# A change to a kernel

A Trainium2 kernel in raw Bass for eight cores. Each change is traced through the code before it is run; then its result is given, and at the end why.

## The inputs

From the reference program:

~~~python
D_MODEL = 1024
BATCH = 8
SEQ = 4096
DEPTH = 1
MLA_HEADS = 8
MLA_NOPE_DIM = 64
MLA_ROPE_DIM = 32
MLA_V_DIM = 64
MLA_Q_RANK = 384
MLA_KV_RANK = 256
MLA_QK_DIM = MLA_NOPE_DIM + MLA_ROPE_DIM
RET_HEADS = 4
RET_QK_DIM = 64
RET_V_DIM = 128
CHUNK = 128
Q_BLOCK = 128
MLA_WIDTH = MLA_HEADS * MLA_V_DIM
RET_WIDTH = RET_HEADS * RET_V_DIM
D_MIX = MLA_WIDTH + RET_WIDTH
IN_SPLITS = (MLA_Q_RANK, MLA_KV_RANK, MLA_ROPE_DIM,
             RET_HEADS * RET_QK_DIM, RET_HEADS * RET_QK_DIM, RET_WIDTH, RET_WIDTH)
IN_COLS = sum(IN_SPLITS)
D_FF = ((8 * D_MODEL + 3 * 256 - 1) // (3 * 256)) * 256
ROPE_BASE = 10000.0
EPS = 1e-6
kernel_name = "hybrid_mla_retention_sandwich_adaln"
def setup_inputs(seed: int = 0) -> dict:
    key = jax.random.key(seed)
    ks = jax.random.split(key, 24)
    L = DEPTH
    nrm = lambda k, shape, fan_in: jax.random.normal(k, shape, jnp.float32) * fan_in ** -0.5
    gain = lambda k, n: 1.0 + 0.05 * jax.random.normal(k, (L, n), jnp.float32)
    return {
        "x": jax.random.normal(ks[0], (BATCH, SEQ, D_MODEL), jnp.float32),
        "c": jax.random.normal(ks[1], (BATCH, D_MODEL), jnp.float32),
        "positions": (jax.random.randint(ks[2], (BATCH, 1), 0, 512, jnp.int32)
                      + jnp.arange(SEQ, dtype=jnp.int32)[None, :]),
        "w_ada": 0.5 * nrm(ks[3], (L, D_MODEL, 6 * D_MODEL), D_MODEL),
        "b_ada": 0.01 * jax.random.normal(ks[4], (L, 6 * D_MODEL), jnp.float32),
        "pre_norm_mix": gain(ks[5], D_MODEL),
        "w_in": nrm(ks[6], (L, D_MODEL, IN_COLS), D_MODEL),
        "q_a_norm": gain(ks[7], MLA_Q_RANK),
        "w_q_b": nrm(ks[8], (L, MLA_Q_RANK, MLA_HEADS * MLA_QK_DIM), MLA_Q_RANK),
        "kv_a_norm": gain(ks[9], MLA_KV_RANK),
        "w_kv_b": nrm(ks[10], (L, MLA_KV_RANK, MLA_HEADS * (MLA_NOPE_DIM + MLA_V_DIM)), MLA_KV_RANK),
        "mla_out_norm": gain(ks[11], MLA_WIDTH),
        "ret_gn_gain": gain(ks[12], RET_WIDTH),
        "w_out": nrm(ks[13], (L, D_MIX, D_MODEL), D_MIX),
        "post_norm_mix": gain(ks[14], D_MODEL),
        "pre_norm_ffn": gain(ks[15], D_MODEL),
        "w_gate": nrm(ks[16], (L, D_MODEL, D_FF), D_MODEL),
        "w_up": nrm(ks[17], (L, D_MODEL, D_FF), D_MODEL),
        "w_down": nrm(ks[18], (L, D_FF, D_MODEL), D_FF),
        "post_norm_ffn": gain(ks[19], D_MODEL),
    }
~~~

## The kernel

This version passes the check below. Parts that the changes do not touch are left out, as marked.

~~~python
import contextlib
import numpy as np
import concourse.bass as bass
import concourse.mybir as mybir
from concourse.bass_utils import run_bass_kernel_spmd
F32 = mybir.dt.float32
BF16 = mybir.dt.bfloat16
I32 = mybir.dt.int32
AF = mybir.ActivationFunctionType
ALU = mybir.AluOpType
T = 4096
D = 1024
NSB = 8
NTB = 32
DFF = 2816
NJ = 22
NZ = 2208
EPS = 1e-6
PI = float(np.pi)
TURN = 6.283185
SCALE = float(96 ** -0.5)
BASE = 16512
MAGIC = 12582912.0
GROUPS = [(0, 384), (384, 288), (672, 512), (1184, 512), (1696, 512)]
FCUTS = [(i * 512, 512) for i in range(5)] + [(2560, 256)]
ORDER = [7, 6, 5, 4, 3, 2, 1, 0]
ADA_AT = {5: 6, 8: 7, 11: 8, 14: 9, 16: 4, 18: 5, 20: 10, 22: 11}
def bcast(v, dims):
    return bass.AP(v.tensor, v.offset, [list(v.ap[0])] + [list(d) for d in dims])
def sm(m, name, i=None):
    a, n = {"gpre1": (0, 8), "gpre2": (8, 8), "qg": (16, 3), "kvg": (19, 2), "og": (21, 8), "bada": (29, 48), "dec": (77, 2), "epw": (79, 4)}[name]
    return m.smallc[:, a:a + n] if i is None else m.smallc[:, a + i:a + i + 1]
SHARED = {
# ... lines 34 to 39 left out
HOME = {n: k for k, v in SHARED.items() for n in v}
class Sig:
    def __init__(self, sem, name, known):
        self.sem, self.name, self.known = sem, name, known
        self.n = 0
        self.counts = {}
    def up(self, name, key, by):
        self.n += by
        assert (name, key) not in self.counts, (name, key)
        self.counts[name, key] = self.n
        return self.sem, by
class Port:
    def __init__(self, sig, name):
        self.sig, self.name = sig, name
    def up(self, key, by=1):
        return self.sig.up(self.name, key, by)
    def at(self, key):
        return self.sig.sem, 1 if self.sig.known is None else self.sig.known[self.name, key]
class Sigs:
    def __init__(self, nc, ctx, counts):
        self.nc, self.ctx, self.known = nc, ctx, counts
        self.sigs = {}
    def __getitem__(self, name):
        home = HOME.get(name, name)
        if home not in self.sigs:
            self.sigs[home] = Sig(self.ctx.enter_context(self.nc.semaphore(home)), home, None if self.known is None else self.known[home])
        return Port(self.sigs[home], name)
    def counts(self):
        return {k: s.counts for k, s in self.sigs.items()}
class Eng:
    def __init__(self, e):
        self.e = e
        self.passed = {}
    def wait_ge(self, sem, n):
        if self.passed.get(sem.name, 0) < n:
            self.passed[sem.name] = n
            self.e.wait_ge(sem, n)
    def matmul(self, out, lhsT, rhs, start, stop, **kw):
        return self.e.matmul(out, lhsT=lhsT, rhs=rhs, start=start, stop=stop, **kw)
    def transpose(self, out, in_, identity):
        return self.e.transpose(out=out, in_=in_, identity=identity)
    def act(self, out, in_, func, **kw):
        return self.e.activation(out=out, in_=in_, func=func, **kw)
    def tt(self, out, a, b, op):
        return self.e.tensor_tensor(out=out, in0=a, in1=b, op=op)
    def ts(self, out, a, s1, op0, s2=None, op1=None):
        if s2 is None:
            return self.e.tensor_scalar(out=out, in0=a, scalar1=s1, scalar2=None, op0=op0)
        return self.e.tensor_scalar(out=out, in0=a, scalar1=s1, scalar2=s2, op0=op0, op1=op1)
    def stt(self, out, a, s, b, op0, op1):
        return self.e.scalar_tensor_tensor(out=out, in0=a, scalar=s, in1=b, op0=op0, op1=op1)
    def cp(self, out, in_):
        return self.e.tensor_copy(out=out, in_=in_)
    def memset(self, ap, v):
        return self.e.memset(ap, v)
    def bn_stats(self, out, in_):
        return self.e.bn_stats(out=out, in_=in_)
    def bn_aggr(self, out, in_):
        return self.e.bn_aggr(out=out, in_=in_)
    def reciprocal(self, out, in_):
        return self.e.reciprocal(out=out, in_=in_)
    def dma(self, out, in_):
        return self.e.dma_start(out=out, in_=in_)
    def dmat(self, out, in_):
        return self.e.dma_start_transpose(out=out, in_=in_)
class Mem:
    def __init__(self, nc, psum):
# ... lines 107 to 110 left out
        self.PB = [p.bitcast(BF16) for p in self.PS]
        K = 1024
        sb = self.sb
        self.at = 0
        c = self.small
        self.identb = c("identb", 128, BF16)
# ... lines 117 to 127 left out
        self.yss, self.yrs = (c(n, 4, F32) for n in ("yss", "yrs"))
# ... lines 129 to 135 left out
        KB, VB, E, Z = 8 * K, 72 * K, 105 * K, 120 * K
# ... lines 137 to 160 left out
        R = Z + 52 * K
# ... lines 162 to 176 left out
        X = VB + 24 * K
        def ring(m, name, at, ex, cols, dt, size):
            return [sb(name, at + i * size if i < m else ex + (i - m) * size, cols, dt) for i in range(4)]
# ... lines 180 to 188 left out
        self.Sf = sb("Sf", R + 25 * K, 256, F32)
        self.Sbf = [sb("Sbf", R + 26 * K + i * 512, 256, BF16) for i in range(2)]
        self.yn = sb("yn", R + 27 * K, 512, F32)
        self.yo = [sb("yo", R + 17 * K + i * K, 512, BF16) for i in range(2)]
        self.Wv = sb("Wv", R + 31 * K, 1024, BF16)
        self.bs = [sb("bs", R + 29 * K + i * 96, 24, F32) for i in range(2)]
        self.jk = sb("jk", R + 34 * K + 512, 384, BF16)
        self.kp1 = sb("kp1", off + 28 * K, 32, F32)
        self.kp2 = sb("kp2", off + 28 * K + 128, 32, F32)
        self.Wvf = self.x[3]
        self.wst = [self.x[0], self.x[1], self.x[2]]
        self.wkst = self.x[3]
        self.ckTb = [sb("ckTb", E + i * 2 * K, 1024, BF16) for i in range(6)]
        self.cqTb = sb("cqTb", E + 12 * K, 1536, BF16)
        self.yg = [sb("yg", o, 512, BF16) for o in (Z + 8 * K, Z + 9 * K, 2048, 3072)]
        self.ynb = [sb("ynb", Z + 10 * K + i * K, 512, BF16) for i in range(2)]
        self.Cq = sb("Cq", Z + 12 * K, 512, F32)
        self.Sq = sb("Sq", Z + 14 * K, 512, F32)
        self.wost = [sb("wost", o, 512, F32) for o in (Z + 16 * K, R + 32 * K)]
        self.mixt = [sb("mixt", o, 512, F32) for o in (Z + 16 * K, R + 32 * K)]
        self.Q = [sb("Q", Z + 18 * K + i * 8 * K, 4096, BF16) for i in range(2)]
        self.Wq = sb("Wq", Z + 34 * K, 3072, BF16)
        self.Wk = sb("Wk", Z + 40 * K, 1024, BF16)
        self.qp = [sb("qp", Z + 42 * K + i * K, 512, BF16) for i in range(2)]
        self.qt = [sb("qt", Z + 44 * K + i * 2 * K, 512, F32) for i in range(2)]
        self.PT = [sb("PT", o, 1024, BF16) for o in (Z + 48 * K, Z + 50 * K, R, R + 2 * K, R + 4 * K, R + 6 * K)]
        self.Wo = [sb("Wo", R + 8 * K + i * 2 * K, 1024, BF16) for i in range(8)]
        self.Y = [sb("Y", o, 2048, F32) for o in (R + 24 * K, Z)]
        self.yT = [sb("yT", VB + 7 * 4224 + i * 2 * K, 1024, BF16) for i in range(2)]
        self.xt3 = [sb("xt3", KB + 56 * K + i * 4 * K, D, F32) for i in range(2)]
        self.bst = [sb("bst", R + 34 * K + i * 64, 12, F32) for i in range(2)]
        self.ybs = sb("ybs", R + 34 * K + 128, 24, F32)
        self.yba = sb("yba", R + 34 * K + 256, 8, F32)
        v = [VB + i * 4224 for i in range(8)]
        k = [KB + i * 8 * K for i in range(8)]
        self.Wg = [sb("Wg", o, 4096 if i < 5 else 2048, BF16) for i, o in enumerate((k[6], k[4], k[2], Z + 34 * K, Z + 18 * K, E + 8 * K))]
        self.Wu = [sb("Wu", o, 4096 if i < 5 else 2048, BF16) for i, o in enumerate((k[5], k[3], k[1], E, k[0], v[2]))]
        self.Wd = [sb("Wd", o, 4096 if i < 5 else 2048, BF16) for i, o in enumerate((R + 8 * K, R + 16 * K, Z + 26 * K, Z + 8 * K, k[7], Z + 44 * K))]
        self.h2T = [sb("h2T", o, 4096, BF16) for o in (v[4], Z)]
        self.h1T = [sb("h1T", o + i * K, 512, BF16) for o, n in ((Z + 48 * K, 12), (R + 24 * K, 8), (Z + 42 * K, 2)) for i in range(n)]
        self.xa = sb("xa", v[3], D, F32)
        self.xn2 = [sb("xn2", o, D, BF16) for o in (v[6], v[6] + 2 * K)]
        self.xb = [sb("xb", v[i], D, F32) for i in range(2)]
        self.t4 = sb("t4", v[7], D, F32)
        self.sgt = [sb("sgt", E + 12 * K + i * K, 512, BF16) for i in range(2)]
        self.G2b = sb("G2b", 4096, D, F32)
    def small(self, name, cols, dt):
        self.at += 32 * (-(-cols * (2 if dt == BF16 else 4) // 32))
        return self.sb(name, self.at - 32 * (-(-cols * (2 if dt == BF16 else 4) // 32)), cols, dt)
    def sb(self, name, off, cols, dt):
        self.n += 1
        assert off + cols * (2 if dt == BF16 else 4) <= 212800, (name, off)
        return self.nc.alloc_sbuf_tensor_at(f"{name}_{self.n}", [128, cols], dt, offset=BASE + off)[:, :]
    def rg(self, lst, m, tb):
        return lst[tb] if tb < 4 else lst[tb % m]
def p_plan():
# ... lines 245 to 250 left out
    for t in range(4, NTB):
# ... lines 252 to 257 left out
        if t == 27:
            p.append(("bwl",))
        p += [("bws", i) for i in {28: (0, 1), 29: (2, 3), 30: (4,)}.get(t, ())]
        p += [("z", t, 3)] + hs[4:6]
        if t + 5 < NTB:
# ... lines 263 to 268 left out
class Ring:
    def __init__(self, banks, free):
        self.banks, self.free, self.n = banks, free, 0
    def take(self, sig, key):
        b = self.banks[self.n % len(self.banks)]
        self.n += 1
        was = []
        for x in b if isinstance(b, tuple) else (b,):
            if x in self.free:
                was.append(self.free[x])
            self.free[x] = sig, key
        return b, was
class Take:
    def __init__(self, sig, key):
        self.sig, self.key = sig, key
def short(si):
    return si >= 5
def copied(si):
    return not short(si + 1)
def qn_sig(s, pair):
    return "qn_act" if (s, pair) == (7, 0) or short(ORDER.index(s) - 1) and s < 7 else "qn"
def kg_sig(pair, t):
    return "kg_act" if pair == 0 and t % 2 == 0 else "kg_dve"
def yT_sig(si):
    return "yT_act" if short(si + 1) and si < 7 else "yT"
def score_items():
    out = []
    for si, s in enumerate(ORDER):
        for h in range(8):
            k = 4 * s
            if short(si):
                it = [((0, kb, 0),) for kb in range(k + 1)] + [((0, k + 1, 128), (384, k + 3, 384)), ((0, k + 2, 256),)]
            else:
                it = [((0, kb, 0), (512, kb + 1, 0)) for kb in range(0, k, 2)]
                it += [((0, k, 0), (512, k + 1, 128)), ((0, k + 2, 256), (256, k + 3, 384))]
            out += [(si, h, parts, n == 0, n == len(it) - 1) for n, parts in enumerate(it)]
    return out
ITEMS = score_items()
LAST = [max(i for i, x in enumerate(ITEMS) if x[0] == si) for si in range(NSB)]
LAG = 3
def cost(u):
    return {"kg": 512, "qn": 512, "qpe": 512, "oproj": 512, "opre": 1024}.get(u[0], 0)
def pieces(u, n, take):
    return [u + (c, n, take if c == 0 else None) for c in range(n)]
def outproj(si):
    def half(j, hf):
        t = Take("mixc" if copied(si) else "mix", (si, j, hf))
        return pieces(("oproj", si, j, hf), 8, t)
    u = [("ystat", si)] + [None] * 6 + [("ysc", si, 0), ("ysc", si, 1)] + [None] * 3 + [
         ("opre", si, 0, Take(yT_sig(si), (si, 0))), None, None, None, ("opre", si, 1, Take(yT_sig(si), (si, 1)))]
    u += half(0, 0)
    for j in range(4):
        u += half(j, 1)
        if j < 2:
            u += [("ysc", si, j + 2), ("opre", si, j + 2, Take(yT_sig(si), (si, j + 2)))]
        nxt = half(j + 1, 0) if j < 3 else []
        u += nxt[:6] + [("ofin", si, j)] + nxt[6:]
        if copied(si):
            u += [None] * 6
        if j < 2 or si < 7:
            u.append(("xl", si + j // 2, (j + 2) % 4))
        if j == 1 and si < 7:
            u += [("yl", si + 1, k) for k in range(4)]
    return u
def q_steps(s):
    n = [pieces(("qn", s, pair), 3, Take(qn_sig(s, pair), (s, pair))) for pair in range(4)]
    r = [pieces(("qpe", s, q4, sw), 3, Take("qt", (s, q4, sw))) for q4 in range(2) for sw in range(2)]
    return r[0] + r[1] + n[0] + n[1] + r[2] + r[3] + n[2] + n[3] + ([("ql", s - 1)] if s else [])
def weave(units, other):
    q = iter(other)
    out = []
    for u in units:
        out.append(u if u else next(q, None))
    return [u for u in out if u] + list(q)
def a_plan():
# ... lines 344 to 350 left out
    def place(u):
        if u[0] == "opre":
            u = u[:-1] + (fr.take(u[-1].sig, u[-1].key),)
        elif isinstance(u[-1], Take):
            u = u[:-1] + (fr.take(u[-1].sig, u[-1].key),)
            held[u[:-3]] = u[-1][0]
        elif u[-1] is None:
            u = u[:-1] + ((held[u[:-3]], []),)
        if u[0] == "ofin":
            u += tuple(held["oproj", u[1], u[2], hf] for hf in range(2))
        p.append(u)
    def kg(pair, t):
        return pieces(("kg", pair, t), 2, Take(kg_sig(pair, t), (t, pair)))
    q = q_steps(7)
    p = [("ql", 7), ("lat", 31), ("kpl", 0)]
# ... lines 366 to 370 left out
    ones = Ring(((0,), (1,)), free)
    acc = Ring((4, 5), free)
    fr.banks, fr.n = (6, 7), 0
    accs = {}
    first = [0] + [x + 1 for x in LAST]
    fill, total, done, spent = [], 0, 0, 0
    for i in range(len(ITEMS) + LAG):
        if i in first and i < len(ITEMS):
            si = ITEMS[i][0]
            assert done == len(fill)
            nq = q_steps(ORDER[si + 1]) if si + 1 < NSB else []
            if si == 0:
                fill = [("rb", 31), ("gs", 31)] + q[9:12] + [("yn", 31)] + [u for t in range(NSB) for u in kg(1, t)] + q[12:]
                fill += [u for pair in (2, 3) for t in range(NSB) for u in kg(pair, t) + [("wol", (pair - 2) * 8 + t)]] + nq + [("yl", 0, k) for k in range(4)]
            else:
                fill = weave(outproj(si - 1), nq)
            if si == 1:
                fill = [("xl", 0, 0), ("xl", 0, 1)] + fill
            if si == 5:
                fr.banks = (2, 3, 6, 7)
                n = len(fill) // 5
                prep = [[("xal", 0, 0)]] + [[("fx", 0, j)] + [("xal", 0, j + 1)] * (j < 3) for j in range(4)]
                fill = [u for j in range(5) for u in prep[j] + fill[j * n:j * n + 10] + [("fq", 0, j)] * (j < 4) + fill[j * n + 10:(j + 1) * n if j < 4 else None]]
                fill += [("xal", 1, 0)] + [("fh", 0, c) for c in range(8)]
            fill = [("fl", w) for w in FLOADS.get(si, ())] + fill + [("fl", w) for w in LATE.get(si, ())]
            total, done, spent = sum(cost(u) for u in fill), 0, 0
        if i < len(ITEMS):
            si, h, parts, begin, end = ITEMS[i]
            sbank = (ones if short(si) else pairs).take("e", i)
            p.append(("S", i, sbank))
        if i >= LAG:
            si_, h_, parts_, begin, end = ITEMS[i - LAG]
            if begin:
                accs[si_, h_] = acc.take("hd", (si_, h_))
            p.append(("PV", i - LAG, accs[si_, h_] if begin else (accs[si_, h_][0], [])))
        if i < len(ITEMS):
            p.append(("E", i, sbank[0]))
            a, b = first[si] + (LAG if si else 0), first[si + 1] - 1
            part = 1.0 if i == b else max(0.0, (i - a + 1) / (b - a + 1)) * (1.3 if si == 0 else 1.0)
            while done < len(fill) and (i == b or i >= a and spent + cost(fill[done]) / 2 <= part * total):
                place(fill[done])
                spent += cost(fill[done])
                done += 1
    p += [("fl", w) for w in (("u", 4), ("d", 2))]
    gu = Ring((0, 1, 2, 3), free)
    dn = Ring((4, 5, 6, 7), free)
    fr.banks = (4, 5, 6, 7)
    fill = outproj(7)
    done = 0
    for k in range(NSB):
        for jj in range(NJ):
            p.append(("gu", k, jj, gu.take("sgt", (k, jj)), gu.take("h1", (k, jj))))
            if k == 0:
                while done < len(fill) and done < (jj + 1) * len(fill) // 7:
                    if fill[done]:
                        place(fill[done])
                    done += 1
                if jj == 7:
                    p.append(("g2l",))
                if jj in DLOADS:
                    p.append(("fl", ("d", DLOADS[jj])))
            if k + 1 < NSB:
                a, b = (6, 4) if k == 0 else (2, 4)
                if jj >= a and jj < a + 4 * b and (jj - a) % b == 0:
                    p.append(("fq", k + 1, (jj - a) // b))
                if jj > a and jj <= a + 4 * b and (jj - a - 1) % b == 0:
                    j = (jj - a - 1) // b
                    p.append(("fx", k + 1, j))
                    if j < 3 or k + 2 < NSB:
                        p.append(("xal", k + 1 + (j + 1) // 4, (j + 1) % 4))
                if k and jj > 17:
                    p += [("fh", k + 1, jj * 2 - 36), ("fh", k + 1, jj * 2 - 35)]
        if k == 0:
            p += [("fh", 1, c) for c in range(8)]
        for j in range(4):
            p.append(("dn", k, j, dn.take("dt", (k, j, 0)), dn.take("dt", (k, j, 1))))
    return p
FLOADS = {1: [("u", 3), ("g", 5)], 2: [("g", 0)], 3: [("u", 0)], 4: [("g", 1)], 5: [("u", 1)], 6: [("g", 2), ("u", 5)], 7: [("u", 2), ("g", 4)]}
DLOADS = {8: 0, 10: 1, 12: 3, 14: 4, 17: 5}
LATE = {6: [("g", 3)]}
def p_banks(plan):
    z = [(s[1], s[2]) for s in plan if s[0] == "z"]
    return {k: i % 4 for i, k in enumerate(z)}, {k: z[i - 4] if i >= 4 else None for i, k in enumerate(z)}
def pe_project(pe, m, G, plan):
    PS, PB = m.PS, m.PB
    for j in range(4):
        pe.wait_ge(*G["xn"].at(j))
        pe.wait_ge(*G["consts_dve"].at("identb"))
        for c in range(8):
            x = pe.transpose(PB[c // 2][:, c % 2 * 512 + j * 128:c % 2 * 512 + (j + 1) * 128], m.xn[j % 6][:, c * 128:(c + 1) * 128], m.identb)
        x.then_inc(*G["xT_full"].up(j))
    pe.wait_ge(*G["scb"].at(0))
# ... lines 463 to 471 left out
def pe_steps(pe, m, G, plan, banks=p_banks(p_plan())):
    PS, PB = m.PS, m.PB
    zb, zprev = banks
    for kind, *a in plan:
# ... lines 476 to 492 left out
        elif kind == "lat":
# ... lines 494 to 504 left out
            for i in range(2):
                pe.transpose(PB[4][:, i * 128:(i + 1) * 128], rqk[:, 256 + i * 128:256 + (i + 1) * 128], m.identb)
            for i in range(2):
                x = pe.transpose(PB[4][:, 256 + i * 128:256 + (i + 1) * 128], ckn[:, i * 128:(i + 1) * 128], m.identb)
# ... lines 509 to 513 left out
            for i in range(3):
                pe.transpose(PB[5][:, 256 + i * 128:256 + (i + 1) * 128], cqn[:, i * 128:(i + 1) * 128], m.identb)
            pe.transpose(PB[5][0:32, 640:768], kpn, m.identb).then_inc(*G["lat_b"].up(t))
        elif kind == "v":
            t, = a
            j, ck = t % 4, m.ckT[t // 4 % 2]
            if t > 0:
                pe.wait_ge(*G["scm"].at({1: 0, 2: 1, 3: 1}.get(t, t - 2)))
                pe.wait_ge(*G["v_act"].at(t - 1))
            pe.wait_ge(*G["lat_act"].at(t))
# ... lines 524 to 527 left out
        elif kind == "ra":
            t, = a
            rkT, bd, rqk, rv = m.rkT[t % 3], m.bd[t % 3], m.rg(m.rqk, 3, t), m.rv[t % 4]
            pe.wait_ge(*G["v_act"].at({0: 0, 1: 1}.get(t, min(t + 1, NTB - 1))))
            pe.wait_ge(*G["lat_dve"].at(min(t + 1, NTB - 1)))
            if t > 0:
# ... lines 534 to 571 left out
def pe_attend(pe, m, G, plan):
    PS, PB = m.PS, m.PB
    def free(was):
        for name, key in was:
            pe.wait_ge(*G[name].at(key))
    for kind, *a in plan:
        if kind in ("lat", "v", "ra", "rb"):
            pe_steps(pe, m, G, [(kind, *a)])
        elif kind == "kg":
# ... lines 581 to 590 left out
            if c == 1:
                x.then_inc(*G["kg_full"].up((t, pair)))
        elif kind in ("qn", "qpe"):
            s, u, *sw, c, n, (bk, was) = a
# ... lines 595 to 606 left out
        elif kind == "S":
# ... lines 608 to 613 left out
            Q = m.Q[si % 2]
# ... lines 615 to 627 left out
            pe.wait_ge(*G["mask" if parts[-1][1] >= 4 * s else "e"].at(i))
            pe.wait_ge(*G["v_act"].at(31))
            pe.wait_ge(*G["v_ones"].at(7))
            for o, kb, c0 in parts:
                vo = kb % 4 * 528 + h * 66
                for j in range(c0 // 128, 4):
                    x = pe.matmul(PS[ab][:, j * 65:(j + 1) * 65], m.PT[i % 6][:, o + j * 128 - c0:o + (j + 1) * 128 - c0], m.V[kb // 4][:, vo:vo + 65],
                                  kb == 0 and j == 0, kb == 4 * s + j, skip_group_check=True)
            x.then_inc(*G["pv"].up(i))
        elif kind == "opre":
            si, j, (bk, was) = a
            free(was)
            pe.wait_ge(*G["ynb"].at((si, j)))
            pe.wait_ge(*G[f"yg_in{j}"].at((si, j)))
            for c in range(8):
                x = pe.transpose(PB[bk][:, c * 128:(c + 1) * 128], (m.ynb[j % 2] if c < 4 else m.yg[j])[:, c % 4 * 128:(c % 4 + 1) * 128], m.identb)
            x.then_inc(*G["yT_full"].up((si, j)))
        elif kind == "oproj":
            si, j, hf, c, n, (bk, was) = a
            free(was)
            pe.wait_ge(*G[yT_sig(si)].at((si, j)))
            pe.wait_ge(*G["wo"].at(15))
            x = pe.matmul(PS[bk], m.yT[j % 2][:, c * 128:(c + 1) * 128], m.Wo[c][:, hf * 512:(hf + 1) * 512], c == 0, c == 7)
            if c == 7:
                x.then_inc(*G["mix_full"].up((si, j, hf)))
        elif kind == "gu":
            n, jj, *bks = a
            g_, q = jj // 4, jj % 4
            w = 4 if g_ < 5 else 2
            h2T = m.h2T[n % 2]
            pe.wait_ge(*G["fh"].at((n, 7)))
            pe.wait_ge(*G[f"wgu{g_}_in"].at(("g" if g_ == 3 else "u", g_)))
            for nm, W, (bk, was) in (("g", m.Wg, bks[0]), ("u", m.Wu, bks[1])):
# ... lines 661 to 673 left out
def act_project(act, m, G, plan):
    PS, PB = m.PS, m.PB
# ... lines 676 to 709 left out
    for c in (2, 3, 6, 7):
        x = act.act(bcast(m.hT[0][:, c * 128:c * 128 + 1], [[D, 4], [1, 128]]), PB[c // 2][:, c % 2 * 512:c % 2 * 512 + 512].rearrange("p (j n) -> p j n", j=4),
                    AF.Identity, scale=m.a1[:, c:c + 1], bias=m.sh1[:, c:c + 1])
    x.then_inc(*G["hT0_act"].up(0))
    act_steps(act, m, G, plan)
def act_x(act, m, G, kind, t):
    xt, xn, st = m.x[t % 4], m.xn[t % 6], m.xst[t % 2]
    if kind == "xq":
        act.wait_ge(*G[f"x_in{t % 4}"].at(t))
        if t > 5:
            act.wait_ge(*(G["xT_full"].at(t - 6) if t < 10 else G[f"hT_in{(t - 6) // 4 % 2}"].at((t - 6) // 4 * 4 + 3)))
        if t > 1:
            act.wait_ge(*G["xn"].at(t - 2))
        act.act(xn, xt, AF.Square, scale=1.0 / 32.0, accum_out=st[:, 0:1]).then_inc(*G["xq"].up(t))
    else:
        act.wait_ge(*G["xr"].at(t))
        act.act(xn, xt, AF.Copy, scale=st[:, 1:2]).then_inc(*G["xn"].up(t))
def act_steps(act, m, G, plan, banks=p_banks(p_plan())):
    PS, PB = m.PS, m.PB
# ... lines 729 to 782 left out
def act_attend(act, m, G, plan):
    PS = m.PS
    for kind, *a in plan:
        if kind in ("lat", "v", "yn"):
            act_steps(act, m, G, [(kind, *a)])
        elif kind == "kg" and kg_sig(a[0], a[1]) == "kg_act" and a[2] == 1:
            pair, t, c, n, (bk, was) = a
            act.wait_ge(*G["kg_full"].at((t, pair)))
            for e in range(2):
                h = pair * 2 + e
# ... lines 793 to 816 left out
        elif kind == "opre" and yT_sig(a[0]) == "yT_act":
            si, j, (bk, was) = a
            act.wait_ge(*G["yT_full"].at((si, j)))
            act.wait_ge(*G["mix_full"].at((si, j - 2, 1) if j > 1 else (si - 1, j + 2, 1)))
            act.act(m.yT[j % 2], m.PB[bk][:, 0:1024], AF.Copy).then_inc(*G["yT_act"].up((si, j)))
        elif kind == "fq":
            n, j = a
            i = n * 4 + j
            act.wait_ge(*G["xa_in"].at(i))
            if i > 1:
                act.wait_ge(*G[f"h2_in{i % 2}"].at(i - 2))
            act.act(m.xn2[i % 2], m.xa, AF.Square, scale=1.0 / 32.0, accum_out=m.xst2[i % 2][:, 0:1]).then_inc(*G["fq"].up(i))
        elif kind == "gu":
            n, jj, (gb, _), _ = a
# ... lines 831 to 843 left out
def dve_project(dve, m, G, plan):
    PS, PB = m.PS, m.PB
    dve.wait_ge(*G["ident_in"].at(0))
    dve.cp(m.identb, m.identf).then_inc(*G["consts_dve"].up("identb"))
    dve.memset(m.mhalf, -0.5)
    dve.memset(m.quart, PI / 2).then_inc(*G["consts_dve"].up("scalars"))
# ... lines 850 to 853 left out
    for ch in range(4):
# ... lines 855 to 859 left out
        if ch == 0:
            dve.wait_ge(*G["pos"].at(0))
            dve.tt(m.turn.rearrange("p (t f) -> p t f", t=32), bcast(m.posf, [[1, 32], [0, 48]]), bcast(m.invt, [[0, 32], [1, 48]]), ALU.mult).then_inc(*G["ang"].up(0))
            dve.ts(m.fturn, m.posrf, m.invr, ALU.mult).then_inc(*G["ang"].up(1))
            dve.wait_ge(*G["ang"].at(0))
            dve.ts(m.whole, m.turn, MAGIC, ALU.add, -MAGIC, ALU.add).then_inc(*G["ang"].up(2))
            dve.wait_ge(*G["ang"].at(1))
            dve.ts(m.fwhole, m.fturn, MAGIC, ALU.add, -MAGIC, ALU.add).then_inc(*G["ang"].up(3))
            dve.wait_ge(*G["ang"].at(2))
            dve.tt(m.turn, m.turn, m.whole, ALU.subtract).then_inc(*G["turn"].up(0))
# ... lines 870 to 885 left out
def dve_steps(dve, m, G, plan, banks=p_banks(p_plan())):
    PS, PB = m.PS, m.PB
    zb = banks[0]
    for kind, *a in plan:
        if kind == "z":
            t, g = a
            Z = PS[zb[t, g]]
# ... lines 893 to 920 left out
        elif kind == "n":
            t, = a
            dve.wait_ge(*G["lr"].at(t))
            if t > 3:
                dve.wait_ge(*G["lat_a"].at(t - 1))
            dve.ts(m.rg(m.ckn, 1, t), PS[zb[t, 1]][:, 0:256], m.lst[t % 2][:, 3:4], ALU.mult).then_inc(*G["ckn"].up(t))
        elif kind == "sg":
            t, = a
# ... lines 929 to 931 left out
        elif kind == "hs":
# ... lines 933 to 935 left out
            v = bcast(hT[:, c * 128:c * 128 + 1], [[D, 4], [1, 128]])
            dve.ts(v, v, m.a1[:, c:c + 1], ALU.mult, m.sh1[:, c:c + 1], ALU.add).then_inc(*G["hs"].up((sb, c)))
        elif kind == "lat":
            t, = a
# ... lines 940 to 951 left out
            dve.cp(m.cqT[sb % 2].rearrange("p (c n) -> p c n", c=3)[:, :, j * 128:(j + 1) * 128], PB[5][:, 256:640].rearrange("p (c n) -> p c n", c=3))
            dve.cp(m.kpT[sb % 2][0:32, j * 128:(j + 1) * 128], PB[5][0:32, 640:768]).then_inc(*G["lat_dve"].up(t))
        elif kind == "ra":
            t, = a
# ... lines 956 to 998 left out
def dve_attend(dve, m, G, plan):
    PS, PB = m.PS, m.PB
    for kind, *a in plan:
        if kind in ("lat", "v", "ra", "rb", "gs", "ada"):
            dve_steps(dve, m, G, [(kind, *a)])
        elif kind == "kg" and kg_sig(a[0], a[1]) == "kg_dve" and a[2] == 1:
            pair, t, c, n, (bk, was) = a
            dve.wait_ge(*G["kg_full"].at((t, pair)))
            for e in range(2):
                h = pair * 2 + e
# ... lines 1009 to 1023 left out
                dve.wait_ge(*G["s_full"].at(LAST[ORDER.index(s) - 2]))
            for e in range(2):
                h = pair * 2 + e
                x = dve.cp(m.Q[ORDER.index(s) % 2][0:64, h * 512:(h + 1) * 512], PS[bk][e * 64:(e + 1) * 64, :])
            x.then_inc(*G["qn"].up((s, pair)))
        elif kind == "PV" and ITEMS[a[0]][4]:
            i, (ab, was) = a
            si, h = ITEMS[i][0:2]
            Y, rc = m.Y[si % 2], m.rc[h % 2]
            acc = PS[ab][:, 0:260].rearrange("p (j v) -> p j v", j=4)
            dve.wait_ge(*G["pv"].at(i))
            if i == LAST[0] // 8:
                dve.wait_ge(*G["ym"].at(31))
                dve.wait_ge(*G["sbf"].at(31))
                dve.wait_ge(*G["ro_full"].at(31))
            elif si == 1:
                dve.wait_ge(*G["kg_full"].at((7, 3)))
                dve.wait_ge(*G["qp_full"].at((7, 1, 1)))
            dve.reciprocal(rc, acc[:, :, 64]).then_inc(*G["rc"].up((si, h)))
            dve.wait_ge(*G["rc"].at((si, h)))
            dve.tt(Y.rearrange("p (j c) -> p j c", j=4)[:, :, h * 64:(h + 1) * 64], acc[:, :, 0:64], bcast(rc, [[1, 4], [0, 64]]), ALU.mult).then_inc(*G["hd"].up((si, h)))
        elif kind == "ystat":
            si, = a
            Y = m.Y[si % 2]
            dve.wait_ge(*G["hd"].at((si, 7)))
            for j in range(4):
                x = dve.bn_stats(m.ybs[:, j * 6:(j + 1) * 6], Y[:, j * 512:(j + 1) * 512])
            x.then_inc(*G["ybs"].up(si))
            dve.wait_ge(*G["ybs"].at(si))
            for j in range(4):
                x = dve.bn_aggr(m.yba[:, j * 2:(j + 1) * 2], m.ybs[:, j * 6:(j + 1) * 6])
            x.then_inc(*G["yba"].up((si, 0)))
            dve.wait_ge(*G["yba"].at((si, 0)))
            ba = m.yba.rearrange("p (j t) -> p t j", t=2)
            if si > 0:
                dve.wait_ge(*G["yrs"].at(si - 1))
            dve.tt(m.yss, ba[:, 0], ba[:, 0], ALU.mult).then_inc(*G["yba"].up((si, 1)))
            dve.wait_ge(*G["yba"].at((si, 1)))
            dve.tt(m.yss, m.yss, ba[:, 1], ALU.add).then_inc(*G["yss"].up(si))
        elif kind == "ysc":
            si, j = a
            dve.wait_ge(*G["yrs"].at(si))
            if j > 1:
                dve.wait_ge(*G["yT_full"].at((si, j - 2)))
            elif si > 0:
                dve.wait_ge(*G["yT_full"].at((si - 1, j + 2)))
            else:
                dve.wait_ge(*G["kp_in1"].at(7))
            dve.ts(m.ynb[j % 2], m.Y[si % 2][:, j * 512:(j + 1) * 512], m.yrs[:, j:j + 1], ALU.mult).then_inc(*G["ynb"].up((si, j)))
        elif kind == "opre" and yT_sig(a[0]) == "yT":
            si, j, (bk, was) = a
            dve.wait_ge(*G["yT_full"].at((si, j)))
            if j > 1 or si > 0:
                dve.wait_ge(*G["mix_full"].at((si, j - 2, 1) if j > 1 else (si - 1, j + 2, 1)))
            elif si == 0:
                dve.wait_ge(*G["pv"].at(LAST[0]))
            dve.cp(m.yT[j % 2], PB[bk][:, 0:1024]).then_inc(*G["yT"].up((si, j)))
        elif kind == "oproj" and a[3] == 7:
            si, j, hf, c, n, (bk, was) = a
            bst, bag = m.bst[j % 2], m.bag[j % 2]
            if j > 1 or si > 0:
                dve.wait_ge(*G["mix"].at((si, j - 2, 1) if j > 1 else (si - 1, j + 2, 1)))
            dve.wait_ge(*G["mix_full"].at((si, j, hf)))
            if copied(si):
                if j or si:
                    dve.wait_ge(*G["x1a"].at((si, j - 1, hf) if j else (si - 1, 3, hf)))
# ... lines 1090 to 1092 left out
                dve.wait_ge(*G["mixc"].at((si, j, hf)))
            dve.bn_stats(bst[:, hf * 6:(hf + 1) * 6], m.mixt[hf] if copied(si) else PS[bk]).then_inc(*G["bst"].up((si, j, hf)))
            if hf == 1:
                dve.wait_ge(*G["bst"].at((si, j, 1)))
# ... lines 1097 to 1099 left out
        elif kind == "ofin":
            si, j, *bks = a
            dve.wait_ge(*G["mr"].at((si, j)))
            for hf, bk in enumerate(bks):
                if not copied(si):
                    dve.wait_ge(*G["x1a"].at((si, j - 1, hf) if j else (si - 1, 3, hf)))
                dve.stt(m.mixt[hf], m.mixt[hf] if copied(si) else PS[bk], m.bag[j % 2][:, 3:4], m.G1b[:, hf * 512:(hf + 1) * 512], ALU.mult, ALU.mult).then_inc(*G["mix"].up((si, j, hf)))
        elif kind == "fx":
            n, j = a
            i = n * 4 + j
            dve.wait_ge(*G["fr"].at(i))
            dve.ts(m.xn2[i % 2], m.xa, m.xst2[i % 2][:, 1:2], ALU.mult).then_inc(*G["xn2"].up(i))
        elif kind == "fh":
            n, c = a
            h2T = m.h2T[n % 2]
            for j in range(4):
                dve.wait_ge(*G[f"h2_in{j % 2}"].at(n * 4 + j))
            v = bcast(h2T[:, c * 128:c * 128 + 1], [[D, 4], [1, 128]])
            dve.ts(v, v, m.a2[:, c:c + 1], ALU.mult, m.sh2[:, c:c + 1], ALU.add).then_inc(*G["fh"].up((n, c)))
        elif kind == "gu":
            n, jj, _, (ub, _) = a
# ... lines 1121 to 1132 left out
def pool_project(pool, m, G, dr, plan):
    def rstd(o, i, n, sig, key):
        pool.ts(o, i, EPS, ALU.add, 1.0, ALU.mult).then_inc(*G[sig + "_eps"].up(key))
        pool.wait_ge(*G[sig + "_eps"].at(key))
        pool.tt(o, o, m.mhalf[:, 0:n], ALU.pow).then_inc(*G[sig].up(key))
    def x_rstd(t):
        pool.wait_ge(*G["xq"].at(t))
        rstd(m.xst[t % 2][:, 1:2], m.xst[t % 2][:, 0:1], 1, "xr", t)
    def w1_load(g):
        a, n = GROUPS[g]
        for hf in range(2):
            pool.dma(m.W1[g][:, hf * 4 * n:(hf + 1) * 4 * n], bass.AP(dr["w1"].tensor, a * D + hf * 512 * n, [[4 * n, 128], [1, 4 * n]])).then_inc(
                *G[f"w1_in{g}"].up(g if hf else (g, "half"), 16))
# ... lines 1146 to 1170 left out
    pool.ts(m.ogh[:, 0:4], sm(m, "og")[:, 0:4], 1.0, ALU.mult, 0.0, ALU.add)
    pool.ts(m.ogh[:, 4:8], sm(m, "og")[:, 4:8], 0.5, ALU.mult, 0.0, ALU.add).then_inc(*G["consts_pool"].up("S"))
    pool_steps(pool, m, G, dr, plan)
def pool_steps(pool, m, G, dr, plan):
    def rstd(o, i, n, sig, key):
        pool.ts(o, i, EPS, ALU.add, 1.0, ALU.mult).then_inc(*G[sig + "_eps"].up(key))
        pool.wait_ge(*G[sig + "_eps"].at(key))
        pool.tt(o, o, m.mhalf[:, 0:n], ALU.pow).then_inc(*G[sig].up(key))
# ... lines 1179 to 1246 left out
def pool_attend(pool, m, G, dr, plan):
    for kind, *a in plan:
# ... lines 1249 to 1265 left out
        elif kind == "wol":
# ... lines 1267 to 1269 left out
            if i == 0:
                pool.wait_ge(*G["ro_full"].at(31))
                for k in range(2):
                    pool.wait_ge(*G[f"yg_out{k}"].at(30 + k))
            pool.ts(m.Wo[c][:, hf * 512:(hf + 1) * 512], m.wost[i % 2], m.ogh[:, c:c + 1], ALU.mult, 0.0, ALU.add).then_inc(*G["wo"].up(i))
        elif kind == "ystat":
            si, = a
            pool.wait_ge(*G["yss"].at(si))
            if si > 0:
                pool.wait_ge(*G["ynb"].at((si - 1, 3)))
            pool.ts(m.yrs, m.yss, EPS, ALU.add, 1.0, ALU.mult).then_inc(*G["yr_eps"].up(si))
            pool.wait_ge(*G["yr_eps"].at(si))
            pool.tt(m.yrs, m.yrs, m.mhalf, ALU.pow).then_inc(*G["yrs"].up(si))
        elif kind == "oproj" and a[2] == 1 and a[3] == 7:
            si, j, *_ = a
            bag = m.bag[j % 2]
            pool.wait_ge(*G["bag"].at((si, j, 1)))
            pool.ts(bag[:, 3:4], bag[:, 2:3], EPS, ALU.add, 1.0, ALU.mult).then_inc(*G["mr_eps"].up((si, j)))
            pool.wait_ge(*G["mr_eps"].at((si, j)))
            pool.tt(bag[:, 3:4], bag[:, 3:4], m.mhalf[:, 0:1], ALU.pow).then_inc(*G["mr"].up((si, j)))
# ... lines 1290 to 1296 left out
        elif kind == "fl":
            w, g = a[0]
            if (w, g) in (("u", 3), ("g", 5)):
                pool.wait_ge(*G["kg_full"].at((7, 3)))
                pool.wait_ge(*G["kg_full"].at((5, 3)))
            elif (w, g) in (("g", 3), ("d", 5)):
                pool.wait_ge(*G["qp"].at((0, 1)))
# ... lines 1304 to 1307 left out
            elif (w, g) == ("d", 3):
                pool.wait_ge(*G["yT_full"].at((7, 3)))
            elif (w, g) == ("d", 4):
                pool.wait_ge(*G["x1_out0"].at((7, 2)))
# ... lines 1312 to 1317 left out
        elif kind == "fq":
            n, j = a
            i = n * 4 + j
            st = m.xst2[i % 2]
            pool.wait_ge(*G["fq"].at(i))
            pool.ts(st[:, 1:2], st[:, 0:1], EPS, ALU.add, 1.0, ALU.mult).then_inc(*G["fr_eps"].up(i))
            pool.wait_ge(*G["fr_eps"].at(i))
            pool.tt(st[:, 1:2], st[:, 1:2], m.mhalf[:, 0:1], ALU.pow).then_inc(*G["fr"].up(i))
        elif kind == "dn":
# ... lines 1327 to 1330 left out
            pool.wait_ge(*G["dr_sum"].at((n, j)))
            pool.ts(st[:, 2:3], st[:, 2:3], EPS, ALU.add, 1.0, ALU.mult).then_inc(*G["dr_eps"].up((n, j)))
            pool.wait_ge(*G["dr_eps"].at((n, j)))
            pool.tt(st[:, 2:3], st[:, 2:3], m.mhalf[:, 0:1], ALU.pow).then_inc(*G["dr"].up((n, j)))
# ... lines 1335 to 1341 left out
    def load_x(t):
        sp.dma(m.x[t % 4], dr["x"][t * 128:(t + 1) * 128, :]).then_inc(*G[f"x_in{t % 4}"].up(t, 16))
    def load_ada(ch):
        sp.dma(m.waf[ch % 3], dr["w_ada"][ch]).then_inc(*G[f"ada_in{ch % 3}"].up(ch, 16))
# ... lines 1346 to 1370 left out
def sp_steps(sp, m, G, dr, plan):
    for kind, *a in plan:
# ... lines 1373 to 1388 left out
        elif kind == "yn":
            t, = a
            sp.wait_ge(*G["ym"].at(t))
            sp.dma(dr["yg"][t * 128:(t + 1) * 128, :], m.yo[t % 2]).then_inc(*G[f"yg_out{t % 2}"].up(t, 16))
        elif kind == "n" and ADA_AT.get(a[0] + 1) in (4, 5, 10, 11):
            ch = ADA_AT[a[0] + 1]
# ... lines 1395 to 1422 left out
def sp_attend(sp, m, G, dr, plan):
    for kind, *a in plan:
# ... lines 1425 to 1462 left out
        elif kind == "yl":
            si, j = a
            tb = ORDER[si] * 4 + j
            if si > 0:
                sp.wait_ge(*G["yT_full"].at((si - 1, j)))
            else:
                sp.wait_ge(*G["kg_full"].at((7, 3)))
                sp.wait_ge(*G["scm"].at(31))
            sp.wait_ge(*G[f"yg_out{tb % 2}"].at(30 + tb % 2))
            sp.dma(m.yg[j], dr["yg"][tb * 128:(tb + 1) * 128, :]).then_inc(*G[f"yg_in{j}"].up((si, j), 16))
        elif kind == "xl":
            si, j = a
# ... lines 1475 to 1480 left out
        elif kind == "ofin":
# ... lines 1482 to 1484 left out
            sp.dma(dr["x1"][tb * 128:(tb + 1) * 128, :], m.xt3[j % 2]).then_inc(*G[f"x1_out{j % 2}"].up((si, j), 16))
        elif kind == "xal":
            n, j = a
            i = n * 4 + j
            if i > 0:
                sp.wait_ge(*G["xn2"].at(i - 1))
            else:
                sp.wait_ge(*G["pv"].at(LAST[4]))
            sp.wait_ge(*G[f"x1_out{j % 2}"].at((n, j)))
            sp.dma(m.xa, dr["x1"][(ORDER[n] * 4 + j) * 128:(ORDER[n] * 4 + j + 1) * 128, :]).then_inc(*G["xa_in"].up(i, 16))
        elif kind == "fx":
            n, j = a
            i = n * 4 + j
            sp.wait_ge(*G["xn2"].at(i))
            if n > 1:
                sp.wait_ge(*G["up"].at((n - 2, NJ - 1)))
            if n == 1:
                sp.wait_ge(*G["ynb"].at((7, 3)))
            sp.dmat(m.h2T[n % 2][:, j * D:(j + 1) * D].rearrange("p (c n) -> p c n", c=8), m.xn2[i % 2]).then_inc(*G[f"h2_in{i % 2}"].up(i, 16))
        elif kind == "g2l":
            sp.wait_ge(*G["x1a"].at((7, 3, 1)))
            sp.wait_ge(*G["g2_out"].at(11))
            sp.dma(m.G2b, dr["g2"]).then_inc(*G["g2b_in"].up(0, 16))
        elif kind == "dn":
            n, j, *_ = a
            if n == 0 and j == 0:
                sp_load_xb(sp, m, G, dr, 0, 0)
                sp_load_xb(sp, m, G, dr, 0, 1)
            sp.wait_ge(*G["oadd"].at((n, j, 1)))
            tb = ORDER[n] * 4 + j
            sp.dma(dr["out"][tb * 128:(tb + 1) * 128, :], m.xb[j % 2]).then_inc(*G[f"stored{j % 2}"].up((n, j), 16))
            if n * 4 + j + 2 < NTB:
                sp_load_xb(sp, m, G, dr, (n * 4 + j + 2) // 4, (j + 2) % 4)
    for i in range(2):
        sp.wait_ge(*G[f"stored{i}"].at((7, 2 + i)))
def sp_load_xb(sp, m, G, dr, n, j):
    tb = ORDER[n] * 4 + j
    if n or j > 1:
        sp.wait_ge(*G[f"stored{j % 2}"].at((n, j - 2) if j > 1 else (n - 1, j + 2)))
    else:
        sp.wait_ge(*G["x1_out1"].at((7, 3)))
        sp.wait_ge(*G["pv"].at(LAST[7]))
    sp.dma(m.xb[j % 2], dr["x1"][tb * 128:(tb + 1) * 128, :]).then_inc(*G[f"xb_in{j % 2}"].up((n, j), 16))
def build(counts):
    nc = bass.Bass("TRN2", target_bir_lowering=False)
    dr = {}
    def DI(name, shape, dt=F32):
        dr[name] = nc.dram_tensor(name, shape, dt, kind="ExternalInput").ap()
# ... lines 1533 to 1554 left out
    dr["out"] = nc.dram_tensor("out", [T, D], F32, kind="ExternalOutput").ap()
    dr["x1"] = nc.dram_tensor("x1_scr", [T, D], F32).ap()
    dr["g2"] = nc.dram_tensor("g2_scr", [128, D], F32).ap()
    dr["yg"] = nc.dram_tensor("yg_scr", [T, 512], BF16).ap()
    dr["cqT"] = nc.dram_tensor("cq_scr", [NSB, 128, 3 * 512], BF16).ap()
    dr["ckT"] = nc.dram_tensor("ck_scr", [NSB, 128, 2 * 512], BF16).ap()
    dr["kpT"] = nc.dram_tensor("kp_scr", [32, T], BF16).ap()
    dr["tab"] = nc.dram_tensor("tab_scr", [3, 128, 512], F32).ap()
    with contextlib.ExitStack() as ctx:
        psum = [ctx.enter_context(nc.psum_tensor(f"banks{i}", [128, 1024], F32))[:, :] for i in range(4)]
        G = Sigs(nc, ctx, counts)
# ... lines 1566 to 1570 left out
            def _(e):
                pe = Eng(e)
                pe_project(pe, m, G, pplan)
                pe_attend(pe, m, G, aplan)
            @block.scalar
            def _(e):
                act = Eng(e)
                act_project(act, m, G, pplan)
                act_attend(act, m, G, aplan)
            @block.vector
            def _(e):
                dve = Eng(e)
                dve_project(dve, m, G, pplan)
                dve_attend(dve, m, G, aplan)
            @block.gpsimd
            def _(e):
                pool = Eng(e)
                pool_project(pool, m, G, dr, pplan)
                pool_attend(pool, m, G, dr, aplan)
            @block.sync
            def _(e):
                sp = Eng(e)
                sp_project(sp, m, G, dr, pplan)
                sp_attend(sp, m, G, dr, aplan)
    return nc, G.counts()
def build_nc():
    counts = build(None)[1]
    return build(counts)[0]
def _consts():
# ... lines 1600 to 1618 left out
    invr = (np.tile(inv_m, 8) / (2 * np.pi))[:, None].astype(f)
    return dict(ident=ident, tri=tri, dmask=dm.reshape(128, 512).astype(f), wkc=wkc.astype(f), invt=invt, invr=invr), epw.astype(f), dec.astype(f)
def _colmajor(v, n):
    return np.ascontiguousarray(np.asarray(v, np.float32).reshape(n, 128).T)
def _blocks(w, rows, cuts):
    out = []
    for a, n in cuts:
        for r in range(0, w.shape[0], rows):
            out.append(w[r:r + rows, a:a + n].reshape(rows // 128, 128, n).transpose(1, 0, 2).reshape(-1))
    return np.ascontiguousarray(np.concatenate(out))
# ... lines 1629 to 1676 left out
_NC = None
def kernel(**inputs):
    global _NC
    if _NC is None:
        _NC = build_nc()
    maps = make_in_maps(inputs, list(range(8)))
    res = run_bass_kernel_spmd(_NC, maps, core_ids=list(range(8)))
    return np.stack([np.asarray(r["out"], np.float32) for r in res.results], axis=0)
~~~

## The check

Each version is built for the chip and then run in the instruction-level simulator with its race detector on. The run must end, and the outputs must be finite and agree with the reference within bounds. A version can fail by a data race, a semaphore race, a deadlock, NaN or inf, wrong values, a read of memory that it has not written, or a refusal by the build. The simulator fills memory that was never written with NaN and refuses most reads of bytes that still belong to an earlier tile. The race detector takes semaphore waits and drains, with what follows from them, as order. Queue order serves between TensorE's matmuls and transposes, except in the row-tile case below; on another engine it does not order a compute instruction's write after an earlier compute instruction's read, whatever the distance. It also counts as data races, when nothing orders them, two engines on one PSUM bank and 32-partition quadrant, reads included; two matmuls from different row tiles of one tiling mode into one bank and quadrant; and two Pool instructions in which different Q7 cores both read or both write the same 16 partitions, the cores being counted from each operand's start partition. A wait on an engine's compute instruction covers its earlier compute instructions. Most reads of SBUF or PSUM bytes last written under another tensor's name are refused, padding included.

## Change 1, to the kernel above

~~~diff
--- before.py
+++ after.py
@@ -201,7 +201,7 @@
         self.ckTb = [sb("ckTb", E + i * 2 * K, 1024, BF16) for i in range(6)]
         self.cqTb = sb("cqTb", E + 12 * K, 1536, BF16)
         self.yg = [sb("yg", o, 512, BF16) for o in (Z + 8 * K, Z + 9 * K, 2048, 3072)]
-        self.ynb = [sb("ynb", Z + 10 * K + i * K, 512, BF16) for i in range(2)]
+        self.ynb = [sb("ynb", o, 512, BF16) for o in (Z + 10 * K, Z + 11 * K, E + 15 * K - K, R + 34 * K + 512)]
         self.Cq = sb("Cq", Z + 12 * K, 512, F32)
         self.Sq = sb("Sq", Z + 14 * K, 512, F32)
         self.wost = [sb("wost", o, 512, F32) for o in (Z + 16 * K, R + 32 * K)]
@@ -314,17 +314,15 @@
     def half(j, hf):
         t = Take("mixc" if copied(si) else "mix", (si, j, hf))
         return pieces(("oproj", si, j, hf), 8, t)
-    u = [("ystat", si)] + [None] * 6 + [("ysc", si, 0), ("ysc", si, 1)] + [None] * 3 + [
-         ("opre", si, 0, Take(yT_sig(si), (si, 0))), None, None, None, ("opre", si, 1, Take(yT_sig(si), (si, 1)))]
+    u = [("ystat", si)] + [None] * 12 + [("ysc", si, j) for j in range(4)] + [None] * 16 + [
+         ("opre", si, 0, Take(yT_sig(si), (si, 0))), ("opre", si, 1, Take(yT_sig(si), (si, 1)))]
     u += half(0, 0)
     for j in range(4):
         u += half(j, 1)
         if j < 2:
-            u += [("ysc", si, j + 2), ("opre", si, j + 2, Take(yT_sig(si), (si, j + 2)))]
+            u += [("opre", si, j + 2, Take(yT_sig(si), (si, j + 2)))]
         nxt = half(j + 1, 0) if j < 3 else []
         u += nxt[:6] + [("ofin", si, j)] + nxt[6:]
-        if copied(si):
-            u += [None] * 6
         if j < 2 or si < 7:
             u.append(("xl", si + j // 2, (j + 2) % 4))
         if j == 1 and si < 7:
@@ -383,16 +381,16 @@
                 fill = [("rb", 31), ("gs", 31)] + q[9:12] + [("yn", 31)] + [u for t in range(NSB) for u in kg(1, t)] + q[12:]
                 fill += [u for pair in (2, 3) for t in range(NSB) for u in kg(pair, t) + [("wol", (pair - 2) * 8 + t)]] + nq + [("yl", 0, k) for k in range(4)]
             else:
-                fill = weave(outproj(si - 1), nq)
+                loads = [("fl", w) for w in FLOADS.get(si, ())]
+                fill = weave(outproj(si - 1), nq + loads)
             if si == 1:
                 fill = [("xl", 0, 0), ("xl", 0, 1)] + fill
             if si == 5:
                 fr.banks = (2, 3, 6, 7)
-                n = len(fill) // 5
-                prep = [[("xal", 0, 0)]] + [[("fx", 0, j)] + [("xal", 0, j + 1)] * (j < 3) for j in range(4)]
-                fill = [u for j in range(5) for u in prep[j] + fill[j * n:j * n + 10] + [("fq", 0, j)] * (j < 4) + fill[j * n + 10:(j + 1) * n if j < 4 else None]]
-                fill += [("xal", 1, 0)] + [("fh", 0, c) for c in range(8)]
-            fill = [("fl", w) for w in FLOADS.get(si, ())] + fill + [("fl", w) for w in LATE.get(si, ())]
+                n = len(fill) // 4
+                fill = [("xal", 0, 0)] + [u for j in range(4) for u in fill[j * n:(j + 1) * n - 5] + [("fq", 0, j)] + fill[(j + 1) * n - 5:(j + 1) * n] + [
+                    ("fx", 0, j), ("xal", (j + 1) // 4, (j + 1) % 4)]] + fill[4 * n:] + [("fh", 0, c) for c in range(8)]
+            fill += [("fl", w) for w in LATE.get(si, ())]
             total, done, spent = sum(cost(u) for u in fill), 0, 0
         if i < len(ITEMS):
             si, h, parts, begin, end = ITEMS[i]
@@ -430,7 +428,7 @@
                 if jj in DLOADS:
                     p.append(("fl", ("d", DLOADS[jj])))
             if k + 1 < NSB:
-                a, b = (6, 4) if k == 0 else (2, 4)
+                a, b = (4, 5) if k == 0 else (2, 4)
                 if jj >= a and jj < a + 4 * b and (jj - a) % b == 0:
                     p.append(("fq", k + 1, (jj - a) // b))
                 if jj > a and jj <= a + 4 * b and (jj - a - 1) % b == 0:
@@ -640,7 +638,7 @@
             pe.wait_ge(*G["ynb"].at((si, j)))
             pe.wait_ge(*G[f"yg_in{j}"].at((si, j)))
             for c in range(8):
-                x = pe.transpose(PB[bk][:, c * 128:(c + 1) * 128], (m.ynb[j % 2] if c < 4 else m.yg[j])[:, c % 4 * 128:(c % 4 + 1) * 128], m.identb)
+                x = pe.transpose(PB[bk][:, c * 128:(c + 1) * 128], (m.ynb if c < 4 else m.yg)[j][:, c % 4 * 128:(c % 4 + 1) * 128], m.identb)
             x.then_inc(*G["yT_full"].up((si, j)))
         elif kind == "oproj":
             si, j, hf, c, n, (bk, was) = a
@@ -1063,13 +1061,12 @@
         elif kind == "ysc":
             si, j = a
             dve.wait_ge(*G["yrs"].at(si))
-            if j > 1:
-                dve.wait_ge(*G["yT_full"].at((si, j - 2)))
-            elif si > 0:
-                dve.wait_ge(*G["yT_full"].at((si - 1, j + 2)))
+            if si > 0:
+                dve.wait_ge(*G["yT_full"].at((si - 1, j)))
             else:
                 dve.wait_ge(*G["kp_in1"].at(7))
-            dve.ts(m.ynb[j % 2], m.Y[si % 2][:, j * 512:(j + 1) * 512], m.yrs[:, j:j + 1], ALU.mult).then_inc(*G["ynb"].up((si, j)))
+                dve.wait_ge(*G["kg_full"].at((5, 3)))
+            dve.ts(m.ynb[j], m.Y[si % 2][:, j * 512:(j + 1) * 512], m.yrs[:, j:j + 1], ALU.mult).then_inc(*G["ynb"].up((si, j)))
         elif kind == "opre" and yT_sig(a[0]) == "yT":
             si, j, (bk, was) = a
             dve.wait_ge(*G["yT_full"].at((si, j)))
~~~

### Trace

1. The diff, hunk by hunk.
 - `self.ynb`: from two tiles to four, at Z+10K, Z+11K, `E + 15 * K - K` and `R + 34 * K + 512`, 1 KiB each.
 - `outproj`: 12 free slots after `ystat`, all four `ysc` together, 16 free slots, two `opre`. The later `ysc` and the six trailing `None` are gone.
 - `a_plan` fill: `FLOADS` enter the weave after `nq`; the `si == 5` split goes from fifths to quarters, moving `xal`, `fq`, `fx`.
 - Tail loop, `k == 0`: `(a, b)` goes from (6, 4) to (4, 5).
 - PE `opre`: reads `m.ynb[j]` instead of `m.ynb[j % 2]`.
 - DVE `ysc`: writes `m.ynb[j]`. It waits on `yT_full(si-1, j)`, or for si = 0 on `kp_in1` and `kg_full(5,3)`.

2. Addresses. E = 105K, Z = 120K, R = 172K. `ynb[2]` covers 119K to 120K, and `ynb[3]` ends at R + 35.5K = 207.5K = 212480 bytes, under the limit of 212800. The printed neighbours of `ynb[3]` are `bst` (ending at R+34K+112), `ybs` (ending at +224), `yba` (ending at +288) and `wost[1]`/`mixt[1]` (ending at R+34K). None overlap it. `jk` starts at the same byte and takes 768 bytes; its accessors are left out. The operand stays SBUF bf16, which is legal for the DVE write and the PE read.

3. Neighbours of `ynb[2]`. `sgt` covers E+12K to E+14K and `Wg[5]` E+8K to E+12K, so both are clear. `Y[1]` starts at Z, just past its end. However, `cqTb = sb("cqTb", E + 12 * K, 1536, BF16)` holds 3072 bytes, E+12K to E+15K. `ynb[2]` is exactly its last 1024 bytes, columns 1024 to 1535, the third chunk of three. Is `cqTb` dead before the first `ysc(0, 2)`?

4. Life of `cqTb`. `q_steps(s)` emits `qn` and `qpe` in `pieces(..., 3, ...)`, three chunks matching rank 384, and ends with `("ql", s - 1)`, the load for the next query block. The plan runs `q_steps(ORDER[si + 1])` in the fill of every si from 0 to 6. The attention-phase cq tile that is printed is `cqTb`, and `dr["cqT"]` keeps all eight blocks for reload. The lines of `ql` and the matmuls of `qn`/`qpe` are left out, so the operand name itself is not seen. The printed layout supports a long life: the early weights `u3` and `g5` take E to E+12K and stop at `cqTb`. Only `sgt`, used after the query work, overlaid it before.

5. Running si = 1. `nq = q_steps(5)` has r0, r1, n0, n1 (12 pieces), r2, r3, n2, n3 (12 pieces) and `ql 4`: 25 units, then two `fl`. The weave puts the first 12 pieces into the first 12 slots, then come `ysc(0,0)` to `ysc(0,3)`, then r2 onward into the next 16 slots. So `ysc(0,2)` writes E+14K to E+15K between two halves of the query products for s = 5. Chunk c = 2 of r2, r3, n2 and n3 still needs the loaded columns 1024 to 1535.

6. Does a wait close that? The DVE waits before `ysc(0,2)` are `yrs(0)`, `kp_in1` at 7 and `kg_full(5,3)`. The last was signalled in the fill of si = 0, before q_steps(6) and long before r2. None names a product of s = 5. On the PE side r2 takes a bank from `fr`, released by the previous use, n0 of `qn`, which the plan places before `ysc`. So r2 has no wait that puts it after `ysc(0,2)` and `ysc(0,2)` has none that puts it after r2. The Trainium skill's overview page says engines run in parallel and synchronise only through semaphores, and that unsynchronised access to the same memory is a real hazard. With `cqTb` as operand, PE read and DVE write are unordered.

7. The same bytes later. `ql 4` reloads `cqTb` near the end of the weave slots, while `opre(0,2)`, which reads `ynb[2]`, comes later, after `half(0,1)`. A reload of those bytes before that transpose would leave it reading `cqTb` bytes. Any later product that does wait on DVE work after `ysc`, such as n2 if its bank waits on `qt` of r2, would read bytes last written as `ynb`. That would be a refused read, but r2 comes earlier.

8. Is the reuse of `ynb` across blocks sound otherwise? `ysc(1, j)` waits on `yT_full(0, j)`, the transposes that read `ynb[j]`. For j = 0 and j = 3 alike the same tile index is used on both sides. This closes. `pool` still waits on `ynb(si-1,3)` before rewriting `yrs`.

9. Banks in `outproj`. Could two banks deadlock with both `opre` back to back? For si below 4, `copied` holds: opre0 takes bank A, opre1 B, half(0,0) A after yT(0), half(0,1) B after yT(1), opre2 A after `mixc(0,0)`, whose DVE wait is at the earlier `oproj` unit. No cycle. For si = 4 four banks give opre0, opre1, h00, h01, opre2, h10, then `ofin 0`; h11 needs `mix(0,0)`, which `ofin 0` has given. With 28 free slots against at most 27 units, no query piece falls into the rest. Closed.

10. `FLOADS` only move later; `place` leaves `("fl", w)` as it is, since its last member is a plain tuple. Their left-out Pool waits cannot be read. This line stays unsettled.

11. The si = 5 quarters. Order is `xal(0,0)`, then `fq(0,0)`, five units, `fx(0,0)`, `xal(0,1)`, and last `fx(0,3)`, `xal(1,0)`. `fq` follows its `xal`, and `xal i` waits on `xn2(i-1)`. `fh` comes after all four. No key repeats. Closed.

12. Tail, k = 0: `fq` at jj 4, 9, 14, 19 and `fx` at 5, 10, 15, 20, below 22. `xal` follows `fx` as before. SP's wait on `ynb(7,3)` at jj 5 is met, because all `ysc(7, j)` are early in the fill. Closed.

13. Weighing. The one open fault is `ynb[2]` on the last third of `cqTb` while query blocks 5 down to 0 are still being produced. First met at `ysc(0,2)` against r2 of s = 5, it is two engines on the same SBUF bytes with no wait between. A refused read of stale bytes is the second candidate. Left-out operand lines leave some doubt about which tile the products read. The forecast is a data race.

Verdict before the run: it fails with a data race (chance of passing: 24 in 100).

### Result

The version failed with a data race.

~~~text
RaceCondition: Single-core race (core 0)
READ(cqTb_149_191) without proper synchronization with prior op WRITE(ynb_156_198) which is DVE instruction #945, but this READ is only synchronized with DVE instructions through #938.
Prior Instruction I-20739 : DVE TensorScalarPtr out=[dt.bfloat16@ynb_156_198_set:[[512, 128], [1, 512]]] in=[dt.float32@Y_186_228_set+1024:[[2048, 128], [1, 512]], dt.float32@yrs_24_66_set+2:[[4, 128], [1, 1]]] op0=AluOpType.mult reverse0=False op1=AluOpType.bypass reverse1=False apply_transpose=False is_tensor_scalar_addr=False is_scalar_tensor_tensor=False is_tensor_tensor_scan=False negate_second_output=False  update:S[ynb]++1
Current Instruction I-4981 :  PE Matmult out=[dt.float32@banks3_set+512:[[1024, 128], [1, 512]]] in=[dt.bfloat16@cqTb_149_191_set+1024:[[1536, 128], [1, 512]], dt.bfloat16@Wq_166_208_set+2688:[[3072, 128], [1, 128]]] start_tensor_calc=False stop_tensor_calc=True tile_size=(128, 128) tile_position=(0, 0)  update:S[qp_full]++1
~~~

## Trying a fix

Steps 5 and 6 found it: DVE #945 is `ysc(0, 2)` writing `ynb_156_198`; PE I-4981 reads `cqTb_149_191` from column 1024, ordered only through #938. While queries remain, `ynb[2]` needs bytes outside `cqTb`: those of `Wk`, dead after `kg_full(7, 3)`, until `Wg[3]` loads.

~~~diff
--- before.py
+++ after.py
@@ -202,5 +202,5 @@
         self.cqTb = sb("cqTb", E + 12 * K, 1536, BF16)
         self.yg = [sb("yg", o, 512, BF16) for o in (Z + 8 * K, Z + 9 * K, 2048, 3072)]
-        self.ynb = [sb("ynb", o, 512, BF16) for o in (Z + 10 * K, Z + 11 * K, E + 15 * K - K, R + 34 * K + 512)]
+        self.ynb = [sb("ynb", o, 512, BF16) for o in (Z + 10 * K, Z + 11 * K, Z + 40 * K, R + 34 * K + 512, E + 14 * K)]
         self.Cq = sb("Cq", Z + 12 * K, 512, F32)
         self.Sq = sb("Sq", Z + 14 * K, 512, F32)
@@ -290,4 +290,6 @@
 def kg_sig(pair, t):
     return "kg_act" if pair == 0 and t % 2 == 0 else "kg_dve"
+def yslot(si, j):
+    return 4 if j == 2 and si > 5 else j
 def yT_sig(si):
     return "yT_act" if short(si + 1) and si < 7 else "yT"
@@ -639,5 +641,5 @@
             pe.wait_ge(*G[f"yg_in{j}"].at((si, j)))
             for c in range(8):
-                x = pe.transpose(PB[bk][:, c * 128:(c + 1) * 128], (m.ynb if c < 4 else m.yg)[j][:, c % 4 * 128:(c % 4 + 1) * 128], m.identb)
+                x = pe.transpose(PB[bk][:, c * 128:(c + 1) * 128], (m.ynb[yslot(si, j)] if c < 4 else m.yg[j])[:, c % 4 * 128:(c % 4 + 1) * 128], m.identb)
             x.then_inc(*G["yT_full"].up((si, j)))
         elif kind == "oproj":
@@ -1066,6 +1068,6 @@
             else:
                 dve.wait_ge(*G["kp_in1"].at(7))
-                dve.wait_ge(*G["kg_full"].at((5, 3)))
-            dve.ts(m.ynb[j], m.Y[si % 2][:, j * 512:(j + 1) * 512], m.yrs[:, j:j + 1], ALU.mult).then_inc(*G["ynb"].up((si, j)))
+                dve.wait_ge(*G["kg_full"].at((7, 3)))
+            dve.ts(m.ynb[yslot(si, j)], m.Y[si % 2][:, j * 512:(j + 1) * 512], m.yrs[:, j:j + 1], ALU.mult).then_inc(*G["ynb"].up((si, j)))
         elif kind == "opre" and yT_sig(a[0]) == "yT":
             si, j, (bk, was) = a
@@ -1298,4 +1300,5 @@
                 pool.wait_ge(*G["kg_full"].at((5, 3)))
             elif (w, g) in (("g", 3), ("d", 5)):
+                pool.wait_ge(*G["yT_full"].at((5, 2)))
                 pool.wait_ge(*G["qp"].at((0, 1)))
                 pool.wait_ge(*G["qn_full"].at((0, 3)))
~~~

For blocks 0 to 5 the tile lies in `Wk`, guarded by `kg_full(7, 3)` before and `yT_full(5, 2)` after. Blocks 6 and 7 use the old bytes once `pv(LAST[6])` covers every query product. The awaited steps precede their waiters in the plan, so no deadlock is expected. Remaining risks are left-out users of `Wk` or of `ynb[3]`'s bytes, and the later weight loads. Passing looks more likely than not. Chance of passing: 72 in 100.

The patched version passed the check.

The run bears out the overlap with `cqTb` and the borrowed bytes of `Wk`, whose readers are in left-out lines; the patched version was not run on a chip. The fault is cured and all four `ysc` stay together. "DVE #945 is `ysc(0, 2)`" says more than the message: `Y_186` is `Y[0]`, so an even block, likely 0. `("d", 5)` shares the new Pool wait without needing it.

## Why change 1 failed

The check orders two engines on the same SBUF bytes only by semaphore waits and drains, with what follows from them. The Trainium skill's overview page likewise says that engines synchronise only through semaphores. A bank wait that leads back to work placed before the write gives no such order. In the kernel before change 1, `ynb` had only Z+10K to Z+12K, clear of `cqTb`.

A chip would be harmed: matmuls that run after the write multiply `ynb` bytes as query latents. The failing version was not run on one.

The trace in hindsight. The forecast was right, and by the real cause. Steps 3 to 6 decided it: the 1024-byte overlap, the live third chunk, and no wait either way. Steps 4 and 5 inferred the operand from left-out lines; the message settles that the products read `cqTb`. The patched version keeps `ynb[3]` on the bytes of `jk` and keeps the later `FLOADS`, so its pass bears out step 2's place for `ynb[3]`, with block 0 now behind `kg_full(7, 3)` instead of `kg_full(5, 3)`, and settles step 10's open point. The added Pool wait is on `("g", 3)` and `("d", 5)`, neither of which is in `FLOADS`. Step 4's "Only `sgt`" claim reaches past the printed lines. The second candidate of step 7, a stale read through the same overlap, is not what the message reports. The patched version uses those bytes only for blocks 6 and 7, after the last query product.

To carry over. When a buffer gains slots at hand-picked offsets, list every tensor covering those bytes and its last reader and writer in the reordered plan, then look for an order from each of them to the new write, and from the last read of the new slot to the next write of those bytes; adding the wait is no help if the old contents are still needed.
